# A change to a kernel

A Trainium2 kernel in Tile. Each change is traced through the code before it is run; then its result is given, and at the end why.

## The inputs

From the reference program:

~~~python
D_MODEL = 1024
BATCH = 1
SEQ = 2048
DEPTH = 1
CHUNK = 64
EPS = 1e-6
D_MLSTM = D_MODEL // 2
D_RGLRU = D_MODEL // 2
D_SSD = D_MODEL // 2
D_MIX = D_MLSTM + D_RGLRU + D_SSD
MLSTM_HEADS = 4
MLSTM_HEAD_DIM = D_MLSTM // MLSTM_HEADS
RGLRU_BLOCKS = 8
RGLRU_BLOCK_DIM = D_RGLRU // RGLRU_BLOCKS
RGLRU_C = 8.0
SSD_HEAD_DIM = 64
SSD_HEADS = D_SSD // SSD_HEAD_DIM
SSD_GROUPS = 2
SSD_STATE = 128
SSD_CONV_CH = D_SSD + 2 * SSD_GROUPS * SSD_STATE
CONV_WIDTH = 4
FFN_CONV_WIDTH = 3
D_FF = 2816
IN_SIZES = (D_MLSTM, D_MLSTM, MLSTM_HEADS, MLSTM_HEADS, D_RGLRU, D_RGLRU, D_SSD, SSD_CONV_CH, SSD_HEADS)
D_IN = D_MLSTM * 2 + MLSTM_HEADS * 2 + D_RGLRU * 2 + D_SSD + SSD_CONV_CH + SSD_HEADS
kernel_name = "hymba_mlstm_rglru_ssd_convffn_sandwich"
_first_inputs = setup_inputs
~~~

The reference program's inputs, by name, type and shape:

~~~text
x: float32 [1, 2048, 1024]
norm_mix_pre: float32 [1, 1024]
norm_mix_post: float32 [1, 1024]
norm_ffn_pre: float32 [1, 1024]
norm_ffn_post: float32 [1, 1024]
w_in: float32 [1, 1024, 3600]
conv_m_w: float32 [1, 4, 512]
conv_m_b: float32 [1, 512]
w_q_m: float32 [1, 4, 128, 128]
w_k_m: float32 [1, 4, 128, 128]
w_v_m: float32 [1, 4, 128, 128]
b_i_m: float32 [1, 4]
b_f_m: float32 [1, 4]
norm_m: float32 [1, 512]
conv_r_w: float32 [1, 4, 512]
conv_r_b: float32 [1, 512]
w_a_r: float32 [1, 8, 64, 64]
b_a_r: float32 [1, 512]
w_x_r: float32 [1, 8, 64, 64]
b_x_r: float32 [1, 512]
lam_r: float32 [1, 512]
conv_s_w: float32 [1, 4, 1024]
conv_s_b: float32 [1, 1024]
dt_bias_s: float32 [1, 8]
a_log_s: float32 [1, 8]
d_skip_s: float32 [1, 8]
norm_s: float32 [1, 512]
w_out: float32 [1, 1536, 1024]
w_up: float32 [1, 1024, 5632]
conv_f_w: float32 [1, 3, 5632]
conv_f_b: float32 [1, 5632]
w_down: float32 [1, 2816, 1024]
~~~

## The kernel

This version passes the check below. Parts that the changes do not touch are left out, as marked.

~~~python
import math
from contextlib import ExitStack
import concourse.bass as bass
import concourse.tile as tile
from concourse import mybir
from concourse.masks import make_identity
from concourse._compat import with_exitstack
F32 = mybir.dt.float32
F32R = mybir.dt.float32r
AF = mybir.ActivationFunctionType
ALU = mybir.AluOpType
P = 128
S = 2048
D = 1024
KT = D // P
TH = 1024
NHALF = S // TH
NCH = TH // P
DFF = 2816
NFF = DFF // P
# ... lines 21 to 29 left out
PRE_D, PRE_D_AT = [(i, j) for i in range(2) for j in range(11)], 20
PRE_B, PRE_U = 11, (8, 11, 14, 17)
# ... lines 32 to 37 left out
NA, ZX, W_AT, S_AT = 2, 5, 0, 1
# ... lines 39 to 41 left out
LAST_K = (3, 2, 4, 1, 0, 5, 9, 6, 8, 7, 11, 10)
# ... lines 43 to 54 left out
NPAR = _n
@with_exitstack
def tile_hymba_layer(ctx: ExitStack, tc: tile.TileContext, io, out, scr):
# ... lines 58 to 60 left out
    def c_tile(shape, name, dt=F32):
        return const.tile(shape, dt, name=name, tag=name)
# ... lines 63 to 65 left out
    def halves(n, k):
        return [c_tile([P, k, NCH], f"{n}{half}") for half in range(NHALF)]
    gt = halves("gt", 20)
    cs = halves("cs", 4)
# ... lines 70 to 79 left out
        nc.scalar.activation(junk, src, AF.Square, accum_out=ss)
        nc.scalar.activation(ss, ss, AF.Sqrt, scale=scale, bias=epst)
        nc.vector.reciprocal(ss, ss)
    def winograd_diffs(out, b11, b12, b21, b22):
        nc.vector.tensor_tensor(out[:, 0], b12, b11, op=ALU.subtract)
        nc.gpsimd.tensor_tensor(out[:, 2], b22, b12, op=ALU.subtract)
        nc.vector.tensor_tensor(out[:, 1], b22, out[:, 0], op=ALU.subtract)
        nc.vector.tensor_tensor(out[:, 3], out[:, 1], b21, op=ALU.subtract)
    def split3(pss, lhs, rhs, first, last):
        lh, ll = lhs
        rh, rl = rhs
        a = nc.tensor.matmul(pss, lh, rh, start=first, stop=False, skip_group_check=True)
        nc.tensor.matmul(pss, lh, rl, start=False, stop=False, skip_group_check=True)
        nc.tensor.matmul(pss, ll, rh, start=False, stop=last, skip_group_check=True)
        return a
    class Product:
        def __init__(self, hp, sp, rp, pu, src, nm, banks, raws=3, cs=4, cps=4):
# ... lines 97 to 103 left out
        def bank(self, nm):
            return self.pu.tile([P, 512], F32, name=nm, tag="pu", bufs=self.banks)
        def parts(self, pool, src, nm, tag, bufs, lo_eng):
            hi = pool.tile([P, 512], F32R, name=nm + "h", tag=tag, bufs=bufs)
            self.last = nc.scalar.activation(hi, src, AF.Copy).ins
            lo = pool.tile([P, 512], F32R, name=nm + "l", tag=tag, bufs=bufs)
            lo_eng.tensor_tensor(lo, src, hi.bitcast(F32), op=ALU.subtract)
            return hi, lo
        def sub(self, nm, a, b, op=ALU.subtract):
            t = self.rp.tile([P, 512], F32, name=nm, tag="T", bufs=self.raws + 2)
            nc.vector.tensor_tensor(t, a, b, op=op)
            return t
        def whole_block(self, name, pool, nm):
            hi, lo = (
                pool.tile([P, 4, 512], F32R, name=nm + name + q, tag="H" + name, bufs=2) for q in "hl"
# ... lines 119 to 122 left out
        def block(self, half, k, name, lo_eng, pool=None, raw=None):
            n = f"{self.nm}A{half}_{k}{name}"
            i, j = int(name[1]) - 1, int(name[2]) - 1
            rp, tag, bufs = raw or (self.rp, "T", self.raws + 2)
            r = rp.tile([P, 512], F32, name=n, tag=tag, bufs=bufs)
            t0 = half * TH + i * 512
# ... lines 129 to 134 left out
            hi, lo = self.H[k][name]
            nc.scalar.activation(hi, r, AF.Copy)
            lo_eng.tensor_tensor(lo, r, hi.bitcast(F32), op=ALU.subtract)
        def sums(self, half, k):
            n = f"{self.nm}S{half}_{k}"
            t0 = half * TH
# ... lines 141 to 144 left out
            a11, a12, a21, a22 = r1[:, 0:512], r2[:, 0:512], r1[:, 512:], r2[:, 512:]
            h = self.H[k]
            s1 = self.sub(n + "s1", a21, a22, ALU.add)
            h["s1"] = self.parts(self.sp("s1"), s1, n + "s1", "Hs1", 8, nc.gpsimd)
            s2 = self.sub(n + "s2", s1, a11)
            h["s2"] = self.parts(self.sp("s2"), s2, n + "s2", "Hs2", 8, nc.gpsimd)
            s4 = self.sub(n + "s4", a12, s2)
            h["s4"] = self.parts(self.sp("s4"), s4, n + "s4", "Hs4", 8, nc.vector)
            s3 = self.sub(n + "s3", a11, a21)
            h["s3"] = self.parts(self.sp("s3"), s3, n + "s3", "Hs3", 8, nc.gpsimd)
        def presum(self, half, k, pools, with_parts):
            (rp, rt, rb), (cp, ct, cb) = pools
            n = f"{self.nm}Q{half}_{k}"
            t0 = half * TH
            r = [rp.tile([P, 2, 512], F32, name=n + q, tag=rt, bufs=rb) for q in "ab"]
            for j in range(2):
                nc.sync.dma_start(r[j].rearrange("p a b -> p (a b)"), self.src[4 * j + k, :, t0 : t0 + TH])
            a11, a21, a12, a22 = r[0][:, 0], r[0][:, 1], r[1][:, 0], r[1][:, 1]
            if with_parts:
                for name, src in (("a11", a11), ("a12", a12), ("a22", a22)):
                    eng = nc.gpsimd if k % 2 else nc.vector
                    self.H[k][name] = self.parts(self.hp, src, n + name, "H" + name, 8, eng)
            c = cp.tile([P, 512], F32, name=n + "c", tag=ct, bufs=cb)
            nc.vector.tensor_tensor(c, a11, a21, op=ALU.subtract)
            nc.vector.tensor_tensor(a21, a21, a22, op=ALU.add)
            nc.vector.tensor_tensor(a11, a21, a11, op=ALU.subtract)
            nc.vector.tensor_tensor(a12, a12, a11, op=ALU.subtract)
            def store():
                for i, q in enumerate((a21, a11, c, a12)):
                    nc.sync.dma_start(self.summed[half, i, :, k], q)
            return store
        def summed_of(self, half, name):
            i = int(name[1]) - 1
            for q in range(2):
                r = self.rp.tile([P, 2, 512], F32, name=f"{self.nm}S{half}_{q}{name}r", tag="raw", bufs=self.raws)
                self.load = nc.sync.dma_start(r, self.summed[half, i, :, 2 * q : 2 * q + 2]).ins
                for j in range(2):
                    k = 2 * q + j
                    eng = nc.vector if k % 2 else nc.gpsimd
                    self.H[k][name] = self.parts(
                        self.sp(name), r[:, j], f"{self.nm}S{half}_{k}{name}", "H" + name, 8, eng
                    )
        def all_sums(self, half):
            t0 = half * TH
            pool = self.sp("s3")
            s3 = [None] * 4
            def entry(k, name, src, eng):
                self.H[k][name] = self.parts(self.sp(name), src, f"{self.nm}S{half}_{k}{name}", "H" + name, 8, eng)
            for k in (0, 1, 3, 2):
                n = f"{self.nm}S{half}_{k}"
                if k in (0, 3):
                    r = [self.rp.tile([P, 2, 512], F32, name=n + q, tag="raw", bufs=self.raws) for q in "ab"]
                    for j in range(2):
                        dst = r[j].rearrange("p a b -> p (a b)")
                        nc.sync.dma_start(dst, self.src[4 * j + k, :, t0 : t0 + TH])
                    (a11, a21), (a12, a22) = ((q[:, 0], q[:, 1]) for q in r)
                else:
                    a = []
                    for q in range(4):
                        t = pool.tile([P, 512], F32, name=f"{n}r{q}", tag="Hs3", bufs=8)
                        o = t0 + 512 * (q % 2)
                        nc.sync.dma_start(t, self.src[4 * (q // 2) + k, :, o : o + 512])
                        a.append(t)
                    a11, a21, a12, a22 = a
                nc.vector.tensor_tensor(a22, a21, a22, op=ALU.add)
                entry(k, "s1", a22, nc.gpsimd if k % 2 else nc.vector)
                if k in (0, 3):
                    nc.vector.tensor_tensor(a21, a11, a21, op=ALU.subtract)
                    s3[k] = a21
                else:
                    s3[k] = self.sub(n + "s3", a11, a21)
                nc.vector.tensor_tensor(a11, a22, a11, op=ALU.subtract)
                entry(k, "s2", a11, nc.gpsimd if k % 2 else nc.vector)
                nc.vector.tensor_tensor(a12, a12, a11, op=ALU.subtract)
                entry(k, "s4", a12, nc.vector)
                yield
# ... lines 221 to 227 stand in the diff
            nc.sync.dma_start(rb, w_ap[:, 2:4, :])
            b11, b21, b22, b12 = ra[:, 0], ra[:, 1], rb[:, 0], rb[:, 1]
            w = {}
            def ent(n, src):
                eng = nc.vector if n in on_dve else nc.gpsimd
                if self.wp1 is not None and n in (("T1", "T2") if sums_first else ("b11", "b21")):
                    w[n] = self.parts(self.wp1, src, nm + n, "w1", 4, eng)
                else:
                    w[n] = self.parts(tp, src, nm + n, "w", self.ws, eng)
# ... lines 237 to 252 stand in the diff
                ent("b21", b21)
            return w
        def last_unit(self, tp, w, nm, after):
            ca = tp.tile([P, TH], F32, name=nm + "ca", tag="c", bufs=self.cs)
            cb = tp.tile([P, TH], F32, name=nm + "cb", tag="c", bufs=self.cs)
            def product(wn, hn):
                pss = self.bank(nm + hn)
                for k in range(4):
                    sl = slice(k * P, (k + 1) * P)
                    split3(pss, (w[wn][0][:, sl], w[wn][1][:, sl]), self.H[k][hn], k == 0, k == 3)
                return pss
            def t(n):
                return (self.kp or tp).tile([P, 512], F32, name=nm + n, tag="cp", bufs=4)
            def step(dst, a, b, op=ALU.add):
                with tc.high_priority(offset=EVAC):
                    nc.vector.tensor_tensor(dst, a, b, op=op)
                return dst
            P1 = product("b11", "a11")
            p1 = t("p1")
            with tc.high_priority(offset=EVAC):
                nc.scalar.activation(p1, P1, AF.Copy)
            P2 = product("b21", "a12")
            step(ca[:, 0:512], P2, p1)
            P6 = product("T2", "s2")
            u2 = step(p1, P6, p1)
            P7 = product("T3", "s3")
            u3 = step(t("u3"), P7, u2)
            P4 = product("T4", "a22")
            step(ca[:, 512:], u3, P4, ALU.subtract)
            after(0, ca, cb)
            P5 = product("T1", "s1")
            step(cb[:, 512:], P5, u3)
            step(u2, P5, u2)
            after(1, ca, cb)
            P3 = product("b22", "s4")
            step(cb[:, 0:512], P3, u2)
            after(2, ca, cb)
            return ca, cb
        def unit(self, tp, w, nm, after=None, sums_first=False):
            H = self.H
            def product(pss, wn, hn, first):
                for k in range(4):
                    sl = slice(k * P, (k + 1) * P)
                    split3(pss, (w[wn][0][:, sl], w[wn][1][:, sl]), H[k][hn], first and k == 0, k == 3)
                done.append(hn)
            def keep(src, n2):
                c_ = (self.kp or tp).tile([P, 512], F32, name=nm + n2, tag="cp", bufs=self.cps)
                nc.scalar.activation(c_, src, AF.Copy)
                return c_
            done = []
            def step():
                if after is not None:
                    after(done[-1])
            ca = tp.tile([P, TH], F32, name=nm + "ca", tag="c", bufs=self.cs)
            cb = tp.tile([P, TH], F32, name=nm + "cb", tag="c", bufs=self.cs)
            if sums_first:
                Z, X, W, U, Y, V = (self.bank(nm + n) for n in "ZXWUYV")
# ... lines 310 to 321 left out
                with tc.high_priority(offset=EVAC):
                    p1 = keep(Y, "p1")
                u2 = (self.kp or tp).tile([P, 512], F32, name=nm + "u2", tag="cp", bufs=self.cps)
# ... lines 325 to 338 left out
            X, Y, Z, V = (self.bank(nm + n) for n in "XYZV")
            product(X, "b11", "a11", True)
            with tc.high_priority(offset=EVAC):
                p1 = keep(X, "p1")
# ... lines 343 to 350 left out
            with tc.high_priority(offset=EVAC):
                p5 = keep(Z, "p5")
            step()
            product(X, "T2", "s2", False)
            with tc.high_priority(offset=EVAC):
                u2 = keep(X, "u2")
# ... lines 357 to 362 left out
            with tc.high_priority(offset=EVAC):
                u3 = keep(X, "u3")
# ... lines 365 to 368 left out
    def conv(tp, c_, taps, bias, tail, half, nm, bufs=4):
        n = len(taps)
        u = tp.tile([P, TH], F32, name=nm, tag="c", bufs=bufs)
        nc.scalar.activation(u, c_, AF.Identity, scale=taps[n - 1], bias=bias)
        for sh in range(1, n):
            w_ = taps[n - 1 - sh]
            nc.vector.scalar_tensor_tensor(
                u[:, sh:], c_[:, 0 : TH - sh], w_, u[:, sh:], op0=ALU.mult, op1=ALU.add
            )
            if half > 0:
                nc.vector.scalar_tensor_tensor(
                    u[:, 0:sh], tail[:, n - 1 - sh :], w_, u[:, 0:sh], op0=ALU.mult, op1=ALU.add
                )
        if half < NHALF - 1:
            nc.vector.tensor_copy(tail, c_[:, TH - (n - 1) : TH])
        return u
    late = []
    def store_late(dst, src, eng=nc.sync):
# ... lines 387 to 396 left out
            return rg.tile([P, *dims], F32, name=nm, tag="cp", bufs=cps)
# ... lines 398 to 452 left out
        nc.scalar.activation(e, ax, AF.Exp, scale=-1.0)
# ... lines 454 to 471 left out
    def load_wo(k, raw=None):
        hp, np_ = wo_pool[:2]
        par = prep_pool[2]
        pool, tag, bufs = raw or ((np_, "nraw", 1) if k < 4 else (wo_pool[2], "raw", 2))
        src = pool.tile([P, D], F32, name=f"wor{k}", tag=tag, bufs=bufs)
# ... lines 477 to 490 left out
    def phase_i():
        c1 = ExitStack()
        ip = c1.enter_context(tc.tile_pool(name="ip", bufs=1))
        hx = ExitStack()
        hp = hx.enter_context(tc.tile_pool(name="hp", bufs=1, reuse_waits="tile", side="right"))
# ... lines 496 to 498 left out
        rp = cx.enter_context(tc.tile_pool(name="rp", bufs=1))
        px_ = ExitStack()
        pu = px_.enter_context(tc.tile_pool(name="pu", bufs=1, space=PSUM))
# ... lines 502 to 511 left out
        par = ip.tile([P, NPAR], F32, name="par", tag="par")
# ... lines 513 to 518 left out
        tails = ip.tile([P, 16, 3], F32, name="tails", tag="tails")
        prod = Product(hp, lambda n: sp, rp, pu, scr["hT"], "i", 6)
        prod.whole, prod.ws = True, 18
        def norm_tile(pool, tt, xt, bufs, blocks=None):
# ... lines 523 to 540 left out
            def store():
                nc.sync.dma_start(scr["hT"][:, :, tt * P : (tt + 1) * P].rearrange("k p t -> p k t"), hT)
# ... lines 543 to 550 left out
            def bank(n):
                return ps.tile([P, 512], F32, name=f"{n}{half}", tag=ptag, bufs=2 if ptag == "px" else 1)
# ... lines 553 to 626 left out
        def t_units(half, tp, tu, between=None, tail=None, w=None):
# ... lines 628 to 681 left out
            def weights(ci):
                src = io["win_n0"] if ci == 0 else io["win_n"][ci - 1]
                ncol = src.shape[2]
                w = []
                for kh in range(2):
                    nm = f"n{half}_{ci}{kh}"
                    hi, lo = place(nm + "h", ncol), place(nm + "l", ncol)
                    early = ci == chunks[0] or chunks[0] == half == 0
                    for q in range(2 if early else 1):
                        ks = slice(2 * q, 2 * q + 2) if early else slice(0, 4)
                        if early:
                            raw = rp.tile([P, 2, ncol], F32, name=f"{nm}r{q}", tag="raw", bufs=prod.raws)
                        else:
                            raw = pools[-1].tile([P, 4, ncol], F32, name=nm + "r", tag="nraw", bufs=rbufs)
                        nc.sync.dma_start(raw, src[:, kh * 4 + ks.start : kh * 4 + ks.stop])
                        nc.scalar.activation(hi[:, ks], raw, AF.Copy)
                        (nc.vector if half == 0 or early else nc.gpsimd).tensor_tensor(
                            lo[:, ks], raw, hi[:, ks].bitcast(F32), op=ALU.subtract
                        )
                    w.append((hi, lo))
                return w, ncol
# ... lines 703 to 738 left out
        def open_pool(ctx_, nm, side="left"):
            return ctx_.enter_context(tc.tile_pool(name=nm, bufs=1, reuse_waits="tile", side=side))
# ... lines 741 to 849 left out
    def prep(tt, ps, tag, bufs=2):
        bp, ident, _ = prep_pool
        def short(nm, dt=F32):
            return bp.tile([P, 4, P], dt, name=f"{nm}{tt}", tag="cp", bufs=CPS)
# ... lines 854 to 868 left out
        nc.scalar.activation(r, r, AF.Sqrt, scale=1.0 / P, bias=epst)
# ... lines 870 to 893 left out
    def out_weights():
        wo_pool.append(wo_ctx.enter_context(tc.tile_pool(name="wp", bufs=1, reuse_waits="tile", side="right")))
# ... lines 896 to 898 left out
    def phase_m(c1, hx, rest, psum, gates):
        mp = c1.enter_context(tc.tile_pool(name="mp", bufs=1, reuse_waits="tile"))
        cp = c1.enter_context(tc.tile_pool(name="mc", bufs=1, reuse_waits="tile"))
# ... lines 902 to 910 left out
            def tile(self, shape, dt, name, tag, bufs):
                if tag == "rw":
                    return bpp.tile(shape, dt, name=name, tag="c", bufs=4)
                if tag in ("r10", "r11", "mt"):
                    return bpp.tile(shape, dt, name=name, tag="cp", bufs=CPS)
                n = math.prod(shape[1:])
                v = self.big[0 : shape[0], self.used : self.used + n]
                self.used += n
                assert self.used <= D
                return v.rearrange("p (a b) -> p a b", a=shape[1]) if len(shape) == 3 else v
        ps = c1.enter_context(tc.tile_pool(name="pm", bufs=1, space=PSUM, reuse_waits="tile"))
        psum.append(ps)
        def bank(nm, tag, bufs=1):
            return ps.tile([P, 512], F32, name=nm, tag=tag, bufs=bufs)
        def t2(nm, shape, tag, bufs):
            return mp.tile(list(shape), F32, name=nm, tag=tag, bufs=bufs)
        def keep(nm, shape):
            return cp.tile(list(shape), F32, name=nm, tag=nm)
# ... lines 929 to 935 left out
        par = keep("mpar", [P, NPAR])
# ... lines 937 to 986 left out
        def mlstm_pre(h, g, loaded, st):
# ... lines 988 to 1000 left out
            W = t2(nm + "W", [P, 2], "Wk", 3)
# ... lines 1002 to 1202 left out
        first = []
# ... lines 1204 to 1213 left out
        def add(gen, n, p0, p1, then=None):
# ... lines 1215 to 1231 left out
    first = phase_i()
    NJ = NFF // 2
    NU = 8
    dram = ctx.enter_context(tc.tile_pool(name="dram", bufs=1, space=bass.MemoryType.DRAM))
    aS = dram.tile([NU, P, NJ, 7, P], F32, name="aS", tag="aS")
    W = {}
# ... lines 1238 to 1267 left out
    def phase_b(up_prod, first):
        ctx2 = ExitStack()
        bp = ctx2.enter_context(tc.tile_pool(name="bp", bufs=1, reuse_waits="tile"))
# ... lines 1271 to 1280 left out
        def mix(tt, y):
            pm = [up_prod.bank(f"mix{tt}_{n}") for n in range(2)]
            order = [(n, k) for n in range(2) for k in range(12)]
            if tt == 0:
                order = [(n, k) for k in range(12) for n in range(2)]
            if tt == NT - 1:
                order = [(n, k) for k in LAST_K for n in range(2)]
# ... lines 1288 to 1292 left out
        def post(tt, pm):
# ... lines 1294 to 1296 left out
            s2 = uh.tile([P, 1], F32, name=f"bs{tt}b", tag="bs", bufs=4)
# ... lines 1298 to 1325 left out
            nc.sync.dma_start(scr["h2T"][:, :, ts_].rearrange("k p t -> p k t"), hT)
        nxt = first
        NT = S // P
        posts = []
        pm = store = None
        for tt in range(NT):
            cur = nxt
# ... lines 1333 to 1337 left out
            rest = mix(tt, cur)
            prev, pm = pm, next(rest)
            if tt + 1 < NT:
                nxt = next(coming)
                for _ in rest:
                    pass
            if tt >= 1:
                posts.append(post(tt - 1, prev))
                next(posts[-1])
                next(posts[-1])
            for _ in rest:
                pass
            if store is not None:
                store()
                store = None
            if PRE_B <= tt < PRE_B + 4:
                store = up_prod.presum(0, tt - PRE_B, ((bp, "uraw", 2), (bp, "us", 1)), True)
        ctx2.close()
        wo_ctx.close()
        return posts[-1], post(NT - 1, pm)
    def phase_u(prod, post_14, post_15):
        c1 = ExitStack()
        up = c1.enter_context(tc.tile_pool(name="up", bufs=1, reuse_waits="tile"))
        us = {
            n: c1.enter_context(tc.tile_pool(name="u" + n, bufs=1, reuse_waits="tile"))
            for n in ("s3", "s4", "s2", "s1")
        }
        uw = c1.enter_context(tc.tile_pool(name="uw", bufs=1, reuse_waits="tile"))
        rp = c1.enter_context(tc.tile_pool(name="urp", bufs=1, reuse_waits="tile"))
        par = up.tile([P, 176], F32, name="upar", tag="upar")
        nc.sync.dma_start(par, io["par"][:, COLS["cfw"][0] : COLS["cfw"][0] + 176])
        ftail = up.tile([P, 2 * NFF, 2], F32, name="ftail", tag="ftail")
        prod.sp, prod.rp, prod.kp = us.get, rp, up
        def next_half(n):
            if n[0] == "s":
                prod.summed_of(1, n)
# ... lines 1374 to 1380 stand in the diff
        with tc.issue_after(prod.load):
            next(post_14, None)
        for n in ("s2", "s4", "s3"):
            prod.summed_of(0, n)
        def finish_b(n):
            if n == "s1":
                next(post_15)
            elif n == "s3":
                with tc.issue_after(prod.load):
                    next(post_15, None)
        def down_head():
            uh = prod.hp
            for j in range(NHEAD):
                r, t = (rp.tile([P, 4, 256], F32, name=f"d{n}{j}", tag="raw", bufs=prod.raws) for n in "rT")
                nc.sync.dma_start(r[:, 0:3], io["wdn"][0, j, :, 0:3])
                nc.sync.dma_start(t, scr["diffs"][0, j])
                wh, wl = (
                    [
                        uh.tile([P, 2, 256], F32R, name=f"d{n}{j}_{i}", tag=("Ha11", "Ha12")[j], bufs=8)
                        for i in range(4)
                    ]
                    for n in "hl"
                )
                for i, src in enumerate((r[:, 0:2], r[:, 2:3], t[:, 0:2], t[:, 2:4])):
                    n = src.shape[1]
                    nc.scalar.activation(wh[i][:, 0:n], src, AF.Copy)
                    nc.gpsimd.tensor_tensor(
                        wl[i][:, 0:n], src, wh[i][:, 0:n].bitcast(F32), op=ALU.subtract
                    )
                W[0, j] = [[w_[i // 2 if i < 3 else (i + 1) // 2][:, i % 2 if i < 3 else (i + 1) % 2] for i in range(7)]
                           for w_ in (wh, wl)]
                for u in range(2):
                    a = rp.tile([P, 7, P], F32, name=f"da{u}_{j}", tag="raw", bufs=prod.raws)
                    nc.sync.dma_start(a, aS[u, :, j])
                    n = ("s2", "s3")[u]
                    (h0, l0), (h1, l1) = (
                        [us[n].tile([P, 4, P], F32R, name=f"d{q}{u}_{j}_{i}", tag="H" + n, bufs=8) for q in "hl"]
                        for i in range(2)
                    )
                    nc.scalar.activation(h0[:, 0:3], a[:, 0:3], AF.Copy)
                    nc.gpsimd.tensor_tensor(l0[:, 0:3], a[:, 0:3], h0[:, 0:3].bitcast(F32), op=ALU.subtract)
                    nc.scalar.activation(h1, a[:, 3:7], AF.Copy)
                    nc.vector.tensor_tensor(l1, a[:, 3:7], h1.bitcast(F32), op=ALU.subtract)
                    A[0, u, j] = blocks_of(h0, 3) + blocks_of(h1, 4), blocks_of(l0, 3) + blocks_of(l1, 4)
        kept = {}
        def store_a(half, j, us_, slots, src, eng):
            dst = aS[4 * half + us_.start : 4 * half + us_.stop, :, j, slots, :]
            eng.dma_start(dst.rearrange("u p i t -> p u (i t)"), src)
        def operand(half, b, ug, h=slice(0, 4), eng=nc.sync):
            j = b % NJ
            n = h.stop - h.start
            v = ug.rearrange("p (u i t) -> p u i t", u=4, i=2)[:, h]
            if b < NJ:
                kept[j] = ug
                store_a(half, j, h, slice(0, 1), v[:, :, 0], eng)
                return None
            w = kept[j].rearrange("p (u i t) -> p u i t", u=4, i=2)[:, h]
            store_a(half, j, h, slice(1, 3), v.rearrange("p u i t -> p u (i t)"), eng)
            a11, a21, a12, a22 = w[:, :, 0], w[:, :, 1], v[:, :, 0], v[:, :, 1]
            c = rp.tile([P, n, P], F32, name=f"us{half}_{j}_{h.start}", tag="T", bufs=prod.raws + 2)
            nc.vector.tensor_tensor(c, a11, a21, op=ALU.subtract)
            nc.vector.tensor_tensor(a21, a21, a22, op=ALU.add)
            nc.vector.tensor_tensor(a11, a21, a11, op=ALU.subtract)
            nc.vector.tensor_tensor(a12, a12, a11, op=ALU.subtract)
            def store():
                for i, q in enumerate((a21, a11, c, a12)):
                    store_a(half, j, h, slice(3 + i, 4 + i), q, eng)
            return store
        def last(cur, nm, half, b):
            u = [prod.hp.tile([P, TH], F32, name=f"{nm}v{blk}", tag="c", bufs=prod.cs) for blk in (b, NFF + b)]
            def conv_part(c_, i, h):
                blk = (b, NFF + b)[i]
                w_ = [par[:, 3 * blk + k : 3 * blk + k + 1] for k in range(3)]
                hs = slice(h * 512, (h + 1) * 512)
                nc.scalar.activation(
                    u[i][:, hs], c_[:, hs], AF.Identity, scale=w_[2], bias=par[:, 132 + blk : 133 + blk]
                )
                for sh in (1, 2):
                    end = TH if h else 512
                    nc.vector.scalar_tensor_tensor(
                        u[i][:, h * 512 + sh : end], c_[:, h * 512 : end - sh], w_[2 - sh],
                        u[i][:, h * 512 + sh : end], op0=ALU.mult, op1=ALU.add,
                    )
                    if h == 0:
                        nc.vector.scalar_tensor_tensor(
                            u[i][:, 0:sh], ftail[:, blk, 2 - sh :], w_[2 - sh], u[i][:, 0:sh],
                            op0=ALU.mult, op1=ALU.add,
                        )
                        nc.vector.scalar_tensor_tensor(
                            u[i][:, 512 : 512 + sh], c_[:, 512 - sh : 512], w_[2 - sh], u[i][:, 512 : 512 + sh],
                            op0=ALU.mult, op1=ALU.add,
                        )
            def gate(h):
                hs = slice(h * 512, (h + 1) * 512)
                nc.vector.tensor_tensor(u[0][:, hs], u[0][:, hs], u[1][:, hs], op=ALU.mult)
                operand(half, b, u[0], slice(2 * h, 2 * h + 2), nc.gpsimd)()
            def after(n, ca, cb):
                if n == 0:
                    down_head()
                    conv_part(ca, 0, 1)
                    conv_part(ca, 0, 0)
                    nc.scalar.activation(u[0], u[0], AF.Gelu_apprx_tanh)
                elif n == 1:
                    conv_part(cb, 1, 1)
                else:
                    conv_part(cb, 1, 0)
                    gate(0)
                    gate(1)
            prod.last_unit(prod.hp, cur, nm, after)
            for j in range(NHEAD):
                for u in range(2):
                    products(0, u, (j,))
        def prediffs(ps_, j):
            r, t = (
                rp.tile([P, 4, 256], F32, name=f"p{ps_}_{j}{n}", tag="raw", bufs=prod.raws) for n in "rT"
            )
            nc.sync.dma_start(r, io["wdn"][ps_, j])
# ... lines 1498 to 1540 stand in the diff
        up_prod = Product(uh, None, None, pu, scr["h2T"], "u", 8, 4, 7)
        up_prod.summed = scr["summed"]
        phase_u(up_prod, *phase_b(up_prod, first))
    def phase_d():
        ctx2 = ExitStack()
        pools = {
            tag: ctx2.enter_context(tc.tile_pool(name="d" + tag, bufs=1, reuse_waits="tile"))
            for tag in ("W2", "W1", "gf", "y", "p1", "ss", "ssd_", "a", "k4", "A", "W0")
        }
        def tile_(shape, name, tag, bufs=1, dt=F32):
            return pools[tag].tile(shape, dt, name=name, tag=tag, bufs=bufs)
        AHEAD = 3
        raw = {}
        fin = {}
        def w_tiles(nm, j):
            tag, n = ("W0", 2) if j in (2, 3) else ("W1", NJ - 4) if j < NJ - 2 else ("W2", 2)
            return [tile_([P, 7, 256], nm + p, tag, 2 * n, F32R) for p in "hl"]
        def weights(ps_, j):
            nm = f"d{ps_}_{j}"
            wr = tile_([P, 4, 256], nm + "r", "k4", 4)
            T = tile_([P, 4, 256], nm + "T", "k4", 4)
            if (ps_, j) in PRE_D:
                nc.sync.dma_start(wr[:, 0:3], io["wdn"][ps_, j, :, 0:3])
                nc.sync.dma_start(T, scr["diffs"][ps_, j])
            else:
                nc.sync.dma_start(wr, io["wdn"][ps_, j])
                winograd_diffs(T, wr[:, 0], wr[:, 3], wr[:, 1], wr[:, 2])
            wh, wl = w_tiles(nm, j)
            nc.scalar.activation(wh[:, 0:3], wr[:, 0:3], AF.Copy)
            nc.gpsimd.tensor_tensor(wl[:, 0:3], wr[:, 0:3], wh[:, 0:3].bitcast(F32), op=ALU.subtract)
            nc.scalar.activation(wh[:, 3:7], T, AF.Copy)
            nc.vector.tensor_tensor(wl[:, 3:7], T, wh[:, 3:7].bitcast(F32), op=ALU.subtract)
            W[ps_, j] = blocks_of(wh), blocks_of(wl)
        def load(ps_, u, j):
            a = tile_([P, 7, P], f"e{ps_}_{u}_{j}a", "a", 3)
            nc.sync.dma_start(a, aS[u, :, j])
            raw[ps_, u, j] = a
        def tokens(ps_, u, j):
            cn = f"e{ps_}_{u}_{j}"
            a = raw.pop((ps_, u, j))
            ah = tile_([P, 7, P], cn + "h", "A", 8, dt=F32R)
            al = tile_([P, 7, P], cn + "l", "A", 8, dt=F32R)
            nc.scalar.activation(ah, a, AF.Copy)
            nc.vector.tensor_tensor(al, a, ah.bitcast(F32), op=ALU.subtract)
            A[ps_, u, j] = blocks_of(ah), blocks_of(al)
        def prefetch(u):
            us = slice(2 * u * P, 2 * (u + 1) * P)
# ... lines 1588 to 1624 left out
        def finish(ps_, u, banks):
            un = f"e{ps_}_{u}"
            R1, R2, R6, R5, R3, R7, R4 = [banks[i // 2][:, i % 2] for i in range(7)]
            p1 = tile_([P, 256], un + "p1", "p1")
# ... lines 1629 to 1690 left out
        def prepare(i):
            if i < len(seq) and seq[i] in place:
                n = place[seq[i]]
                if n + 1 < len(todo):
                    load(*todo[n + 1])
                ps_, u, j = todo[n]
                if ps_ == 0 and u == 0:
                    weights(0, j)
                if ps_ == 0 and u == 1 and j in W_AGAIN:
                    weights(0, W_AGAIN.index(j))
                tokens(ps_, u, j)
# ... lines 1702 to 1707 left out
        for i, (ps_, u, j) in enumerate(seq):
# ... lines 1709 to 1723 left out
        for st in pending:
# ... lines 1725 to 1738 left out
    par = np.concatenate(
        [
            cols(g["norm_mix_pre"]), cols(g["norm_ffn_pre"]),
            taps(g["conv_m_w"]), cols(g["conv_m_b"]),
            taps(g["conv_r_w"]), cols(g["conv_r_b"]), cols(g["b_a_r"]), cols(g["b_x_r"]), cols(g["lam_r"]),
            taps(g["conv_s_w"]), cols(g["conv_s_b"]),
# ... lines 1745 to 1768 left out
    wup_u = pairs(g["w_up"][0].reshape(D, 2, NFF, P).transpose(0, 2, 1, 3))
    wdn = g["w_down"][0].reshape(2, NFF // 2, P, 2, 2, 256).transpose(3, 1, 2, 4, 0, 5)
    wdn = wdn.reshape(2, NFF // 2, P, 4, 256)[:, :, :, [0, 1, 3, 2], :]
# ... lines 1772 to 1792 left out
def _program(arrays):
# ... lines 1794 to 1796 left out
    io = {
        k: nc.dram_tensor(f"in_{k}_dram", a.shape, mybir.dt.from_np(a.dtype), kind="ExternalInput").ap()
        for k, a in arrays.items()
    }
    out = nc.dram_tensor("out_0_dram", (S, D), F32, kind="ExternalOutput").ap()
    with _tile.TileContext(nc) as tc:
        with tc.tile_pool(name="scr", bufs=1, space=bass.MemoryType.DRAM) as dp:
# ... lines 1804 to 1807 left out
                "gate": dp.tile([S, D], F32, name="gate", tag="gate"),
                "yn": dp.tile([S, D], F32, name="yns", tag="yns"),
                "yrT": dp.tile([4, P, S], F32, name="yrT", tag="yrT"),
                "summed": dp.tile([NHALF, 4, P, 4, 512], F32, name="summed", tag="summed"),
                "diffs": dp.tile([2, NFF // 2, P, 4, 256], F32, name="diffs", tag="diffs"),
# ... lines 1813 to 1826 left out
~~~

## The check

Each version is built for the chip and then run in the instruction-level simulator with its race detector on. The run must end, and the outputs must be finite and agree with the reference within bounds. A version can fail by a data race, a semaphore race, a deadlock, NaN or inf, wrong values, a read of memory that it has not written, or a refusal by the build. The simulator fills memory that was never written with NaN and refuses most reads of bytes that still belong to an earlier tile. Tile gives a tile its slot at its first write; tiles of one tag take their slots in the order in which the code first writes them, while other ready work may be reordered; a deadlock over slots is found when the kernel is built.

## Change 1, to the kernel above

~~~diff
--- before.py
+++ after.py
@@ -221,7 +221,7 @@
             for k in (0, 1, 3, 2):
                 entry(k, "s3", s3[k], nc.vector if k % 2 else nc.gpsimd)
             yield
-        def weights(self, tp, w_ap, nm, sums_first=False, on_dve=()):
+        def weights(self, tp, w_ap, nm, sums_first=False, on_dve=(), diffs=None, save=None):
             ra = self.rp.tile([P, 2, 512], F32, name=nm + "ra", tag="raw", bufs=self.raws)
             nc.sync.dma_start(ra, w_ap[:, 0:2, :])
             rb = self.rp.tile([P, 2, 512], F32, name=nm + "rb", tag="raw", bufs=self.raws)
@@ -237,16 +237,26 @@
             if not sums_first:
                 ent("b11", b11)
                 ent("b21", b21)
-            T1 = self.sub(nm + "T1", b12, b11)
-            T2 = self.sub(nm + "T2", b22, T1)
-            T4 = self.sub(nm + "T4", T2, b21)
+            def loaded(i):
+                t = self.rp.tile([P, 512], F32, name=f"{nm}T{i + 1}", tag="T", bufs=self.raws + 2)
+                nc.sync.dma_start(t, diffs[:, i])
+                return t
+            if diffs is not None:
+                T1, T2, T4 = (loaded(i) for i in (0, 1, 3))
+            else:
+                T1 = self.sub(nm + "T1", b12, b11)
+                T2 = self.sub(nm + "T2", b22, T1)
+                T4 = self.sub(nm + "T4", T2, b21)
             if not sums_first:
                 ent("T4", T4)
             ent("T1", T1)
             ent("T2", T2)
             ent("b22", b22)
-            T3 = self.sub(nm + "T3", b22, b12)
+            T3 = self.sub(nm + "T3", b22, b12) if diffs is None else loaded(2)
             ent("T3", T3)
+            if save is not None:
+                for i, t in enumerate((T1, T2, T3, T4)):
+                    nc.sync.dma_start(save[:, i], t)
             if sums_first:
                 ent("b11", b11)
                 ent("T4", T4)
@@ -1374,7 +1384,8 @@
             else:
                 for k in range(4):
                     prod.block(1, k, n, nc.gpsimd if k % 2 else nc.vector)
-        w = prod.weights(uw, io["wup_u"][0], "uw0_0", False, ("b21", "b22"))
+        wT = dram.tile([NFF, P, 4, 512], F32, name="wT", tag="wT")
+        w = prod.weights(uw, io["wup_u"][0], "uw0_0", False, ("b21", "b22"), save=wT[0])
         prod.summed_of(0, "s1")
         with tc.issue_after(prod.last):
             next(post_15)
@@ -1498,43 +1509,265 @@
             winograd_diffs(t, r[:, 0], r[:, 3], r[:, 1], r[:, 2])
             return lambda: nc.sync.dma_start(scr["diffs"][ps_, j], t)
         order = [b for j in range(NJ) for b in (j, NJ + j)]
-        store = sums_ = None
-        for half in range(NHALF):
-            for at, b in enumerate(order):
-                nm = f"u{half}_{b}"
-                for st in (store, sums_):
-                    if st is not None:
-                        st()
-                store = sums_ = None
-                if PRE_D_AT <= half * NFF + at < PRE_D_AT + len(PRE_D):
-                    store = prediffs(*PRE_D[half * NFF + at - PRE_D_AT])
-                if half == 0 and at in PRE_U:
-                    store = prod.presum(1, PRE_U.index(at), ((rp, "raw", prod.raws), (rp, "T", prod.raws + 2)), False)
-                after = next_half if half == 0 and b == NFF - 1 else finish_b if half + b == 0 else None
-                res = []
-                sums_first = half == (b < NFF - 1) and b in (0, NFF - 1)
-                nxt = half * NFF + at + 1
-                cur = w
-                if nxt < NHALF * NFF:
-                    h2, b2 = nxt // NFF, order[nxt % NFF]
-                    w = prod.weights(
-                        uw, io["wup_u"][b2], f"uw{h2}_{b2}", h2 == (b2 < NFF - 1) and b2 in (0, NFF - 1),
-                        ("T4",) if h2 == (b2 < NFF - 1) and b2 in (0, NFF - 1) else (),
+        N = NHALF * NFF
+        W_ = {0: w}
+        def where(n):
+            half, at = divmod(n, NFF)
+            return half, at, order[at], f"u{half}_{order[at]}"
+        def sums_first(n):
+            return n in (NFF - 1, NFF)
+        def prepare(n):
+            half, _, b, _ = where(n)
+            first = sums_first(n)
+            W_[n] = prod.weights(
+                uw, io["wup_u"][b], f"uw{half}_{b}", first, ("T4",) if first else (),
+                wT[b] if half else None, None if half else wT[b],
+            )
+        def conv_taps(half, u, c, blk, sh):
+            w_ = par[:, 3 * blk + 2 - sh : 3 * blk + 3 - sh]
+            if half:
+                nc.vector.scalar_tensor_tensor(u, c[:, 2 - sh : 2 - sh + TH], w_, u, op0=ALU.mult, op1=ALU.add)
+            else:
+                nc.vector.scalar_tensor_tensor(
+                    u[:, sh:], c[:, 2 : 2 + TH - sh], w_, u[:, sh:], op0=ALU.mult, op1=ALU.add
+                )
+        def c_tile(nm):
+            return prod.hp.tile([P, TH + 2], F32, name=nm, tag="c", bufs=prod.cs)
+        def unit_events(n, at):
+            half, pos, b, nm = where(n)
+            t0, t1 = 28 * n, 28 * (n + 1)
+            st = {}
+            dve, act = nc.vector.tensor_tensor, nc.scalar.activation
+            def step(bk, wn, hn, first, k):
+                if first and k == 0:
+                    st[bk] = prod.bank(nm + bk)
+                sl = slice(k * P, (k + 1) * P)
+                w = W_[n][wn]
+                split3(st[bk], (w[0][:, sl], w[1][:, sl]), prod.H[k][hn], first and k == 0, k == 3)
+            for q, (bk, wn, hn, first) in enumerate((
+                ("X", "b11", "a11", True), ("Y", "b21", "a12", True), ("V", "T4", "a22", True),
+                ("Z", "T1", "s1", True), ("X", "T2", "s2", False), ("Z", "b22", "s4", False),
+                ("X", "T3", "s3", False),
+            )):
+                for k in range(4):
+                    at(t0 + 4 * q + k, step, bk, wn, hn, first, k)
+            def keep(name, bk):
+                st[name] = prod.kp.tile([P, 512], F32, name=nm + name, tag="cp", bufs=prod.cps)
+                act(st[name], st[bk], AF.Copy)
+            def c_of(i):
+                name, blk = ("ca", "cb")[i], (b, NFF + b)[i]
+                st[name] = c_tile(nm + name)
+                if half:
+                    act(st[name][:, 0:2], ftail[:, blk, :], AF.Copy)
+            def evac(name, h, x, y, op=ALU.add):
+                dve(st[name][:, 2 + 512 * h : 514 + 512 * h], st[x], st[y], op=op)
+            at(t0 + 4, keep, "p1", "X")
+            at(t0 + 9.4, c_of, 0)
+            at(t0 + 9.5, evac, "ca", 0, "Y", "p1")
+            at(t0 + 16, keep, "p5", "Z")
+            at(t0 + 20, keep, "u2", "X")
+            at(t0 + 24.1, c_of, 1)
+            at(t0 + 24.2, evac, "cb", 0, "Z", "u2")
+            at(t1, keep, "u3", "X")
+            at(t1, evac, "cb", 1, "X", "p5")
+            at(t1 + 0.8, evac, "ca", 1, "u3", "V", ALU.subtract)
+            def conv0(i):
+                name, blk = ("ca", "cb")[i], (b, NFF + b)[i]
+                st["u", i] = prod.hp.tile([P, TH], F32, name=f"{nm}v{blk}", tag="c", bufs=prod.cs)
+                act(
+                    st["u", i], st[name][:, 2:], AF.Identity, scale=par[:, 3 * blk + 2 : 3 * blk + 3],
+                    bias=par[:, 132 + blk : 133 + blk],
+                )
+            def tap(i, sh):
+                conv_taps(half, st["u", i], st[("ca", "cb")[i]], (b, NFF + b)[i], sh)
+            def tails():
+                for i in range(2):
+                    act(ftail[:, (b, NFF + b)[i], :], st[("ca", "cb")[i]][:, TH:], AF.Copy)
+            def gelu():
+                act(st["u", 0], st["u", 0], AF.Gelu_apprx_tanh)
+            def gate():
+                dve(st["u", 0], st["u", 0], st["u", 1], op=ALU.mult)
+            at(t1 + 1.0, conv0, 1)
+            at(t1 + 2.8, conv0, 0)
+            if half == 0:
+                at(t1 + 4.6, tails)
+            at(t1 + 4.4, tap, 1, 1)
+            at(t1 + 6.3, tap, 1, 2)
+            at(t1 + 8.3, tap, 0, 1)
+            at(t1 + 10.2, tap, 0, 2)
+            at(t1 + 13, gelu)
+            at(t1 + 15.2, gate)
+            for t, f in operand_steps(half, b, st):
+                at(t1 + t, f)
+        def operand_steps(half, b, st):
+            j = b % NJ
+            h = slice(0, 4)
+            def view(u):
+                return u.rearrange("p (u i t) -> p u i t", u=4, i=2)
+            def keep():
+                kept[j] = st["u", 0]
+                store_a(half, j, h, slice(0, 1), view(kept[j])[:, :, 0], nc.sync)
+            def blocks():
+                w, v = view(kept[j]), view(st["u", 0])
+                return w[:, :, 0], w[:, :, 1], v[:, :, 0], v[:, :, 1]
+            def store_blocks():
+                store_a(half, j, h, slice(1, 3), view(st["u", 0]).rearrange("p u i t -> p u (i t)"), nc.sync)
+            def s3():
+                a11, a21, _, _ = blocks()
+                st["c"] = rp.tile([P, 4, P], F32, name=f"us{half}_{j}", tag="T", bufs=prod.raws + 2)
+                nc.vector.tensor_tensor(st["c"], a11, a21, op=ALU.subtract)
+            def s1():
+                _, a21, _, a22 = blocks()
+                nc.vector.tensor_tensor(a21, a21, a22, op=ALU.add)
+            def s2():
+                a11, a21, _, _ = blocks()
+                nc.vector.tensor_tensor(a11, a21, a11, op=ALU.subtract)
+            def s4():
+                a11, _, a12, _ = blocks()
+                nc.vector.tensor_tensor(a12, a12, a11, op=ALU.subtract)
+            def store_sums():
+                a11, a21, a12, _ = blocks()
+                for i, q in enumerate((a21, a11, st["c"], a12)):
+                    store_a(half, j, h, slice(3 + i, 4 + i), q, nc.sync)
+            if b < NJ:
+                return [(17, keep)]
+            return [(17, store_blocks), (17.2, s3), (18.2, s1), (19.2, s2), (22, s4), (25, store_sums)]
+        def weight_events(n, at):
+            half, pos, b, _ = where(n)
+            nm = f"uw{half}_{b}"
+            t0 = 28 * (n - 1)
+            w = W_[n] = {}
+            st = {}
+            def load():
+                for name, ks in (("ra", slice(0, 2)), ("rb", slice(2, 4))):
+                    st[name] = rp.tile([P, 2, 512], F32, name=nm + name, tag="raw", bufs=prod.raws)
+                    nc.sync.dma_start(st[name], io["wup_u"][b, :, ks])
+                st.update(b11=st["ra"][:, 0], b21=st["ra"][:, 1], b22=st["rb"][:, 0], b12=st["rb"][:, 1])
+            def load_t():
+                for i in (3, 0, 1, 2):
+                    t = rp.tile([P, 512], F32, name=f"{nm}T{i + 1}", tag="T", bufs=prod.raws + 2)
+                    nc.sync.dma_start(t, wT[b, :, i])
+                    st[f"T{i + 1}"] = t
+            def diff(name, x, y):
+                st[name] = prod.sub(nm + name, st[x], st[y])
+            def store_t(*which):
+                for i in which:
+                    nc.sync.dma_start(wT[b, :, i - 1], st[f"T{i}"])
+            def hi(name):
+                w[name] = [
+                    uw.tile([P, 512], F32R, name=nm + name + q, tag="w", bufs=prod.ws) for q in "hl"
+                ]
+                nc.scalar.activation(w[name][0], st[name], AF.Copy)
+            def lo(name, eng):
+                eng.tensor_tensor(w[name][1], st[name], w[name][0].bitcast(F32), op=ALU.subtract)
+            at(t0 - 28 + (9 if aux(n - 3) else 2), load)
+            early = 5 if sums_first(n) else 0
+            if half:
+                at(t0 - 28 + 21, load_t)
+            else:
+                at(t0 + 1.7 - early, diff, "T1", "b12", "b11")
+                at(t0 + 2.4 - early, diff, "T2", "b22", "T1")
+                at(t0 + 3.1 - early, diff, "T4", "T2", "b21")
+                at(t0 + 12.2 - 2 * early, diff, "T3", "b22", "b12")
+                at(t0 + 5.1, store_t, 1, 2, 4)
+                at(t0 + 13.1, store_t, 3)
+            names = ("T1", "T2", "b22", "T3", "b11", "T4", "b21") if early else (
+                "b11", "b21", "T4", "T1", "T2", "b22", "T3"
+            )
+            for i, (name, th, tl) in enumerate(zip(
+                names, (-1, 2.5, 5, 7, 11, 15, 19), (0, 4.0, 6.2, 8.2, 12.1, 16.5, 20.2)
+            )):
+                at(t0 + th, hi, name)
+                at(t0 + tl, lo, name, nc.vector if i else nc.gpsimd)
+        def aux(n):
+            half, at = divmod(n, NFF)
+            if half == 0 and at in PRE_U:
+                return "sums", PRE_U.index(at)
+            if 0 <= n - PRE_D_AT < len(PRE_D):
+                return "diffs", PRE_D[n - PRE_D_AT]
+            return None
+        def aux_events(n, at):
+            t0 = 28 * n
+            kind, q = aux(n)
+            nm = f"x{n}"
+            st = {}
+            def raw(name):
+                st[name] = rp.tile([P, 4, 256], F32, name=nm + name, tag="raw", bufs=prod.raws)
+                return st[name]
+            if kind == "diffs":
+                ps_, j = q
+                def load():
+                    nc.sync.dma_start(raw("r"), io["wdn"][ps_, j])
+                def make():
+                    r, t = st["r"], raw("t")
+                    winograd_diffs(t, r[:, 0], r[:, 3], r[:, 1], r[:, 2])
+                def store():
+                    nc.sync.dma_start(scr["diffs"][ps_, j], st["t"])
+            else:
+                k = q
+                def halves(t):
+                    t = t.rearrange("p a b -> p (a b)")
+                    return t[:, 0:512], t[:, 512:]
+                def load():
+                    for j, name in enumerate("rt"):
+                        nc.sync.dma_start(
+                            raw(name).rearrange("p a b -> p (a b)"), prod.src[4 * j + k, :, TH : 2 * TH]
+                        )
+                def make():
+                    (a11, a21), (a12, a22) = halves(st["r"]), halves(st["t"])
+                    c = st["c"] = rp.tile([P, 512], F32, name=nm + "c", tag="T", bufs=prod.raws + 2)
+                    nc.vector.tensor_tensor(c, a11, a21, op=ALU.subtract)
+                    nc.vector.tensor_tensor(a21, a21, a22, op=ALU.add)
+                    nc.vector.tensor_tensor(a11, a21, a11, op=ALU.subtract)
+                    nc.vector.tensor_tensor(a12, a12, a11, op=ALU.subtract)
+                def store():
+                    (a11, a21), (a12, a22) = halves(st["r"]), halves(st["t"])
+                    for i, x in enumerate((a21, a11, st["c"], a12)):
+                        nc.sync.dma_start(prod.summed[1, i, :, k], x)
+            at(t0 + 17.5, load)
+            at(t0 + 26, make)
+            at(t0 + 28 + 3, store)
+        def steady(first, end):
+            ev = []
+            def at(t, f, *args):
+                ev.append((t, len(ev), f, args))
+            for n in range(first, end):
+                unit_events(n, at)
+                if aux(n) and n < end - 1:
+                    aux_events(n, at)
+            for n in range(first + 1, end + 1):
+                weight_events(n, at)
+            with tc.manual_schedule():
+                for _, _, f, args in sorted(ev, key=lambda e: e[:2]):
+                    f(*args)
+        def single(n, after):
+            half, at, b, nm = where(n)
+            store = None
+            if aux(n):
+                store = prediffs(*aux(n)[1]) if aux(n)[0] == "diffs" else None
+            if n + 1 not in W_:
+                prepare(n + 1)
+            res = []
+            for c_, blk in zip(prod.unit(prod.hp, W_[n], nm, after, sums_first(n)), (b, NFF + b)):
+                res.append(
+                    conv(
+                        prod.hp, c_, [par[:, 3 * blk + k : 3 * blk + k + 1] for k in range(3)],
+                        par[:, 132 + blk : 133 + blk], ftail[:, blk, :], half, f"{nm}v{blk}", prod.cs,
                     )
-                if nxt == NHALF * NFF:
-                    last(cur, nm, half, b)
-                    continue
-                for c_, blk in zip(prod.unit(prod.hp, cur, nm, after, sums_first), (b, NFF + b)):
-                    res.append(
-                        conv(
-                            prod.hp, c_, [par[:, 3 * blk + k : 3 * blk + k + 1] for k in range(3)],
-                            par[:, 132 + blk : 133 + blk], ftail[:, blk, :], half, f"{nm}v{blk}", prod.cs,
-                        )
-                    )
-                ug, uv = res
-                nc.scalar.activation(ug, ug, AF.Gelu_apprx_tanh)
-                nc.vector.tensor_tensor(ug, ug, uv, op=ALU.mult)
-                sums_ = operand(half, b, ug, eng=nc.gpsimd if half and at == NFF - 2 else nc.sync)
+                )
+            ug, uv = res
+            nc.scalar.activation(ug, ug, AF.Gelu_apprx_tanh)
+            nc.vector.tensor_tensor(ug, ug, uv, op=ALU.mult)
+            sums_ = operand(half, b, ug)
+            for st in (store, sums_):
+                if st is not None:
+                    st()
+        single(0, finish_b)
+        steady(1, NFF - 1)
+        single(NFF - 1, next_half)
+        single(NFF, None)
+        steady(NFF + 1, N - 1)
+        last(W_[N - 1], where(N - 1)[3], 1, where(N - 1)[2])
         c1.close()
     pu = ctx.enter_context(tc.tile_pool(name="puu", bufs=1, space=PSUM, reuse_waits="tile"))
     with tc.tile_pool(name="uh", bufs=1, reuse_waits="tile") as uh:
~~~

### Trace

1. The diff, hunk by hunk.
 - `Product.weights` gains `diffs` and `save`. With `diffs`, T1, T2, T4 and T3 are loaded into tag "T". With `save`, all four are written to DRAM.
 - A DRAM tile `wT` of [22, 128, 4, 512] is added, and the first `weights` call saves to `wT[0]`.
 - The half/at loop is replaced by `single(0)`, `steady(1, 21)`, `single(21)`, `single(22)`, `steady(23, 43)` and `last` for 43. `steady` sorts events by time under `tc.manual_schedule()`. It touches tags "c" (now TH+2 wide for ca and cb), "cp", "raw", "T", "w", the "pu" banks, `ftail`, `aS`, `scr["diffs"]` and `summed`.

2. Is `wT` complete before it is read? `N = NHALF * NFF` is 44. In half 0, `save=wT[0]` covers b=0, `prepare(1)` inside `single(0)` covers order[1]=11, and `weight_events` for n=2..21 run `store_t, 1, 2, 4` and `store_t, 3`. That is 1+1+20 = 22 blocks. Index i in `save[:, i]` runs over T1, T2, T3, T4, and `store_t` writes `wT[b, :, i - 1]` from `T{i}`, the same layout. Reads begin with `prepare(22)`, which takes T1, T2, T4 from 0, 1, 3 and T3 from 2. All 22 blocks have a writer in program order, and Tile tracks the dependency.

3. Do the weights of each unit exist? `steady(1, 21)` makes n=2..21 and `single(21)` finds 22 absent and prepares it. `single(22)` prepares 23, `steady(23, 43)` makes 24..43, and `last` uses `W_[43]`. The entries b11, b21, T4, T1, T2, b22, T3 cover what `last_unit` names. `sums_first` is n in (21, 22), that is b=21 in half 0 and b=0 in half 1, the same two units as the old expression.

4. Is the unit arithmetic intact? For n=1, t0=28. X takes b11·a11 at 28..31, and p1 is kept at 32. Y ends at 35 and `evac ca 0` follows at 37.5. Z takes T1·s1 at 40..43, and p5 is kept at 44. X adds T2·s2 at 44..47, and u2 is kept at 48. Z adds b22·s4 at 48..51, and cb left is Z+u2 at 52.2. X adds T3·s3 at 52..55, u3 and cb right follow at 56, and ca right is u3−V at 56.8. These are P1+P2, P1+P6+P5+P3, P1+P6+P7+P5 and P1+P6+P7−P4. Each bank opens with `first and k == 0`, so the later group on X or Z adds, as the Trainium skill's PSUM page says of a matmul without `first_mm`.

5. Are the two extra ca/cb columns read unwritten? In half 0, `conv_taps` reads `c[:, 2 : 2 + TH - sh]` and `conv0` reads `[:, 2:]`, so columns 0 and 1 are not touched. In half 1, `c_of` fills `[:, 0:2]` from `ftail[:, blk, :]` before the taps read from 2−sh. `tails` takes `[:, TH:]`, two columns, and the singles go through `conv`, whose `tail` copy is also two columns. Every blk gets its tail in half 0. The width closes.

6. Do the "c" slots (`prod.cs` = 7) form a cycle in the fixed order? Relative to the first unit of a pair: ca 9.4, cb 24.1, u1 29, u0 30.8, then 37.4, 52.1, 57, 58.8, 65.4. The kept u0 lives until `store_sums` at 56+25 = 81. At 65.4 the live tiles are u0 of both units, u1, the older ca (until 66.2) and the new ca: five. Even strict rotation reuses the kept slot seven tiles later at 85, after 81. No cycle appears.

7. "raw" has 4 slots. Weight n loads two at 28(n−2)+2, last used around 28(n−1)+12 in a usual unit. Auxiliary loads come at 28m+17.5, when weight m+1 is finished and weight m+2 holds two. The next weight load moves to +9 when `aux(n - 3)` holds, after that auxiliary's store at +3. For n=21, order `early` uses b21 until 28·20+20.2, which overlaps an auxiliary load of unit 20 at 28·20+17.5. Whether that load occurs is the next question. For "w", `ws` is set in left-out lines, so that count cannot be formed; nothing printed shows a cycle.

8. Does every old auxiliary job still run? The old loop ran `prediffs(*PRE_D[half * NFF + at - PRE_D_AT])` for positions 20..41, with `PRE_D_AT` 20 and 22 entries. The sums jobs at 8, 11, 14, 17 lie inside `steady(1, 21)` and satisfy `n < end - 1` = 20. Position 20 is also in `range(1, 21)`, and `aux(20)` returns ("diffs", PRE_D[0]) = ("diffs", (0, 0)). The guard is `if aux(n) and n < end - 1`, and 20 < 20 is false, so `aux_events(20, at)` is never called.

9. Is (0, 0) done elsewhere? `single(21)` calls `aux(21)`, giving PRE_D[1] = (0, 1). `single(22)` gives (0, 2). `steady(23, 43)` covers 23..41, giving (0, 3) to (1, 10); its excluded unit 42 has no auxiliary, since 42−20 = 22 is not below 22. `single(0)` has none. So in the printed lines no store to `scr["diffs"][0, 0]` remains. The printed change leaves `PRE_D` and `PRE_D_AT` as they were.

10. Who reads those bytes? In `last`, `after(0, ...)` calls `down_head`, whose first trip j=0 runs `nc.sync.dma_start(t, scr["diffs"][0, j])`. Then `nc.scalar.activation(wh[i][:, 0:n], src, AF.Copy)` and the subtraction carry `t[:, 0:2]` and `t[:, 2:4]` into the weights of W[0, 0], used by `products(0, u, (j,))`. In `phase_d`, `weights(0, 0)`, wherever called, also takes the `PRE_D` branch and loads the same block. `diffs` is a DRAM tile with the other 21 blocks written, so the tile as a whole has writers and the build has no evident reason to object.

11. Which symptom comes first? Step 7's overlap does not arise, because the auxiliary load of unit 20 is absent. The missing block is certain on every schedule. The simulator fills unwritten memory with NaN, and block (0, 0) never belonged to an earlier tile that could trigger a refusal. The load brings NaN into SBUF, and the hi/lo split and the down-projection matmuls pass it on to the output. The cause is a read of unwritten DRAM and the visible failure is NaN, so E ranks above G. A slot deadlock on "w" under the fixed order is only possible, resting on unseen `ws`. The forecast is failure by NaN originating at `diffs[0, 0]`.

Verdict before the run: it produces NaN or inf (chance of passing: 5 in 100).

### Result

The version produced NaN or inf.

~~~text
NonfiniteError: diffs_64 has 131072 nan elements, 100%
~~~

## Trying a fix

Steps 8 to 10 found it: the message's 131072 is 128·4·256, exactly the one block diffs[0, 0] whose writer the guard `n < end - 1` drops at unit 20. The repair must schedule that unit's auxiliary events; the guard excludes no other job, since aux(42) is None.

~~~diff
--- before.py
+++ after.py
@@ -1734,5 +1734,5 @@
             for n in range(first, end):
                 unit_events(n, at)
-                if aux(n) and n < end - 1:
+                if aux(n):
                     aux_events(n, at)
             for n in range(first + 1, end + 1):
~~~

Unit 20 now loads at 577.5, computes at 586 and stores at 591, all inside the first steady list. Of the four "raw" slots, weight 21 holds at most two and weight 20 finished at 548.5, so two are free and every earlier user precedes in order. All 22 blocks gain a writer. The build already accepted the other slots; what remains is a numerical or race fault that the NaN stopped the run from showing. Chance of passing: 85 in 100.

The patched version passed the check.

The pass confirms that unit 20's job closes the fault and that its two raw tiles fit the fixed order; the patched version was not run on a chip. The patch cures the fault: the block is written before it is read. It gives up no part of the change, and the printed code shows no other place to mend. "All 22 blocks gain a writer" is false: 21 already had one, and only the first gains it.

## Why change 1 failed

The check's rule that memory never written holds NaN decides the case: a float32 DRAM scratch block with a reader and no emitted writer still holds NaN when it is read, and here the run reported it at `diffs_64`. The first reader is likely `down_head` at j = 0, since `NHEAD` is left out.

In the original kernel the loop called `prediffs(*PRE_D[half * NFF + at - PRE_D_AT])` for position 20 too. A chip would be harmed too (not run): by the code, the down projection would use whatever bytes the DRAM scratch held.

The trace in hindsight. The trace's forecast was right, and steps 8 and 9 decided it by evaluating the guard at `n` = 20 and finding no other writer. Step 7 is false in "last used around 28(n−1)+12 in a usual unit": `b22` sits sixth in `names`, so `lo` reads the raw tile at 28(n−1)+16.5. The auxiliary load at 17.5 still comes later, so the conclusion stands. Step 11 has the NaN pass on to the output, but the message names `diffs_64`, so the run reported it at the scratch tile already.

The "w" count rested on left-out lines, and step 10 left open who calls `weights(0, 0)`. The first run settles the doubt of a slot deadlock over "w": the build finds such a deadlock, and change 1 was built and reached the simulator. The patched version also emits the unit 20 load that overlaps weight 21's `b21`, and still builds: no weight 22 events compete in that `steady`.

To carry over. When a loop is split into ranges with special end units, evaluate each guard at both ends of every range and match each scratch block's reader to a writer that is still emitted.
